# A change to a kernel

A Trainium2 kernel in raw Bass. Each change is traced through the code before it is run; then its result is given, and at the end why.

## The inputs

From the reference program:

~~~python
D_MODEL = 2048
BATCH = 1
SEQ = 256
DEPTH = 1
N_HEADS = 16
QK_NOPE_DIM = 128
QK_ROPE_DIM = 64
V_HEAD_DIM = 128
Q_LORA_RANK = 768
KV_LORA_RANK = 512
CONV_CHANNELS = D_MODEL
CONV_WIDTH = 31
CONV_PAD = CONV_WIDTH // 2
D_FF = 5632
ROPE_THETA = 10000.0
NORM_EPS = 1e-6
Q_BLOCK = 128
POS_OFFSET_MAX = 1024
COLS_CONV = 2 * CONV_CHANNELS
COLS_QDOWN = Q_LORA_RANK
COLS_KVDOWN = KV_LORA_RANK
COLS_KROPE = QK_ROPE_DIM
COLS_GATE_CONV = D_MODEL
COLS_GATE_MLA = D_MODEL
IN_COLS = COLS_CONV + COLS_QDOWN + COLS_KVDOWN + COLS_KROPE + COLS_GATE_CONV + COLS_GATE_MLA
IN_SPLITS = list(np.cumsum([COLS_CONV, COLS_QDOWN, COLS_KVDOWN, COLS_KROPE, COLS_GATE_CONV]).tolist())
kernel_name = "hybrid_conformer_mla_gated_encoder"
~~~

The reference program's inputs, by name, type and shape:

~~~text
x: float32 [1, 256, 2048]
positions: int32 [1, 256]
ffn1_norm_g: float32 [1, 2048]
ffn1_w_gate: float32 [1, 2048, 5632]
ffn1_w_up: float32 [1, 2048, 5632]
ffn1_w_down: float32 [1, 5632, 2048]
mix_norm_g: float32 [1, 2048]
w_in: float32 [1, 2048, 9536]
conv_w_dw: float32 [1, 31, 2048]
conv_b_dw: float32 [1, 2048]
conv_ln_g: float32 [1, 2048]
conv_ln_b: float32 [1, 2048]
conv_w_pw_out: float32 [1, 2048, 2048]
mla_q_norm_g: float32 [1, 768]
mla_w_uq: float32 [1, 768, 3072]
mla_kv_norm_g: float32 [1, 512]
mla_w_ukv: float32 [1, 512, 4096]
mla_w_o: float32 [1, 2048, 2048]
w_out: float32 [1, 2048, 2048]
ffn2_norm_g: float32 [1, 2048]
ffn2_w_gate: float32 [1, 2048, 5632]
ffn2_w_up: float32 [1, 2048, 5632]
ffn2_w_down: float32 [1, 5632, 2048]
final_norm_g: float32 [2048]
~~~

## The kernel

This version passes the check below. Parts that the changes do not touch are left out, as marked.

~~~python
from contextlib import ExitStack
import numpy as np
import concourse.bass as bass
from concourse import mybir
F32 = mybir.dt.float32
F32R = mybir.dt.float32r
I32 = mybir.dt.int32
ALU = mybir.AluOpType
ACT = mybir.ActivationFunctionType
AX = mybir.AxisListType
P = 128
T = 256
D = 2048
KT = D // P
# ... lines 15 to 17 left out
PAIRS = N_HEADS // 2
# ... lines 19 to 21 left out
KVT = KV_RANK // P
# ... lines 23 to 27 left out
EPS = 1e-6
WIDE = 512
DEEP = 2
SLOTS = 4
UNIT = WIDE * DEEP
AHEAD = SLOTS
# ... lines 34 to 38 left out
        self.kind, self.stage, self.i, self.width, self.deep, self.u0 = kind, stage, i, width, deep, u0
        self.n = deep // DEEP
        self.last = u0 + self.n - 1
        self.pair = 0
        self.act_before = 0
        self.dve_before = 0
# ... lines 45 to 54 left out
class Plan:
    def __init__(self):
        self.groups, self.turns, self.units = [], [], []
# ... lines 58 to 98 left out
        self.ends = {g.last: n for n, g in enumerate(self.groups)}
# ... lines 100 to 107 left out
    def add(self, kind, stage, i, width, deep):
        g = Group(kind, stage, i, width, deep, self.u)
        g.act_before, g.dve_before = self.acts, self.dves
# ... lines 111 to 129 left out
    def stage(self, name):
        return [g for g in self.groups if g.stage == name]
    def at(self, name):
        return self.stage(name)[0].u0
def encoder(nc, streams, xt_in, x_in, pos_in, gains_in, final_in, taps_in, const_in, freq_in, out):
    plan = Plan()
    groups, turns, units = plan.groups, plan.turns, plan.units
    n_units = len(units)
    H0 = plan.heads
    M0 = plan.at("mla_out")
    with ExitStack() as ctx:
        def sb(name, shape, dt=F32, stack=ctx):
            return stack.enter_context(nc.sbuf_tensor(name, shape, dt))
        def sem(name):
            return ctx.enter_context(nc.semaphore(name))
        raw = sb("raw", [P, SLOTS, UNIT])
        w_hi = sb("w_hi", [P, SLOTS, UNIT], F32R)
        w_lo = sb("w_lo", [P, SLOTS, UNIT], F32R)
        x = sb("x", [P, 2, D])
        h = sb("h", [P, KT, 2, T], F32R)
        identity = sb("identity", [P, P])
        gains = sb("gains", [P, 5 * KT + QT + KVT, 1])
        taps = sb("taps", [P, KT, TAPS + 1])
        pos_i = sb("pos_i", [P, 2], I32)
        pos_f = sb("pos_f", [P, 2])
        freq = sb("freq", [P, 2, ROPE])
        trig = sb("trig", [P, 2, 2, ROPE])
        sums = sb("sums", [P, 8, 2, 4])
# ... lines 158 to 163 stand in the diff
        rstd_ln = sb("rstd_ln", [P, 2])
        neg_mean = sb("neg_mean", [P, 2])
        row_max = sb("row_max", [P, 2, 2])
        row_sum = sb("row_sum", [P, 2, 2])
# ... lines 168 to 173 left out
        angle = sb("angle", [P, 2, 2, ROPE], F32, outs)
        laps = sb("laps", [P, 2, 2, ROPE], F32, outs)
        outs.close()
        prod = sb("prod", [P, 2, WIDE])
# ... lines 178 to 184 stand in the diff
        outs.close()
        outs = ExitStack()
        x0_squares = sb("x0_squares", [P, 2, D], F32, outs)
        sb("before_xt", [P, FT * 2 * T - KT * T - 2 * D], F32, outs)
        xt = sb("xt", [P, KT, T], F32, outs)
        outs.close()
        padded = sb("padded", [P, KT, T + 2 * PAD])
# ... lines 192 to 194 left out
        attn = sb("attn", [P, KT, 2, T], F32R, outs)
# ... lines 196 to 210 left out
        sig_mla = sb("sig_mla", [P, 2, D])
        outs = ExitStack()
        conv_tok = sb("conv_tok", [P, 2, D], F32, outs)
# ... lines 214 to 221 left out
        at = 0
        for name, n in (("ffn1", KT), ("mix", KT), ("ffn2", KT), ("ln_g", KT), ("ln_b", KT), ("q", QT), ("kv", KVT)):
            gain[name] = gains[:, at:at + n, :]
            at += n
        bank = [ctx.enter_context(nc.psum_tensor(f"bank{n}", [P, WIDE], F32)) for n in range(6)]
# ... lines 227 to 232 stand in the diff
        x_loaded = sem("x_loaded")
        small_loaded = sem("small_loaded")
        final_loaded = sem("final_loaded")
        hi_ready = sem("hi_ready")
        lo_ready = sem("lo_ready")
        unit_used = sem("unit_used")
        by_act = sem("by_act")
        by_dve = sem("by_dve")
# ... lines 241 to 244 left out
        squared = sem("squared")
        var_ready = sem("var_ready")
        root_ready = sem("root_ready")
        factor_ready = sem("factor_ready")
# ... lines 249 to 251 left out
        table_loaded = sem("table_loaded")
        xt_hi = sem("xt_hi")
        xt_lo = sem("xt_lo")
# ... lines 255 to 275 left out
        mean_ready = sem("mean_ready")
        ln_squared = sem("ln_squared")
        ln_scaled = sem("ln_scaled")
        ln_hi = sem("ln_hi")
# ... lines 280 to 285 stand in the diff
        def banks(g):
            return bank[2 * g.pair], bank[2 * g.pair + 1]
        def columns_of(g):
            return slice(WIDE * g.i, WIDE * (g.i + 1))
        def freed(g):
            return (by_act, g.act_before + 2) if g.kind in ON_ACT else (by_dve, g.dve_before + 2)
# ... lines 292 to 294 left out
        STAT = {"x0": 1, "mix": 2, "kv": 3, "q": 4, "ln": 5, "ffn2": 6, "final": 7}
        SQUARED = {"mix": 8, "kv": 10, "q": 12, "ffn2": 20, "final": 28}
        NEXT_STAT = {"ffn1_down": "mix", "w_out": "ffn2", "ffn2_down": "final"}
        FACTOR_OF = {"ffn1_up": "x0", "conv_in": "mix", "ffn2_up": "ffn2"}
        NEXT_GAIN = {"ffn1_down": "mix", "w_out": "ffn2"}
        FACTOR = {"ffn1_down": 0.5, "w_out": 1.0, "ffn2_down": 0.5}
        KV_END, Q_END = plan.stage("latents")[0].last, plan.stage("latents")[2].last
# ... lines 302 to 307 stand in the diff
        def taps_due(u):
            n = int(0.85 * max(0, min(u, QR0) - CONV0)) + max(0, u - H0 - 4)
            open_groups = sum(u >= g.last + 7 for g in plan.stage("conv_in") if g.kind == "glu")
            return min(n, TAPS * open_groups, N_TAPS)
# ... lines 312 to 319 left out
        @block.sync
        def _(sp):
            def load(u):
                stage, at, n = units[u]
# ... lines 324 to 336 stand in the diff
            sp.dma_start(pos_i[:, :], pos_in).then_inc(small_loaded, 16)
            for u in range(KT // DEEP, n_units):
                if u == plan.at("ffn2_up") + 8:
# ... lines 340 to 351 stand in the diff
                n = units[u][2]
                j = u % SLOTS
                act.wait_ge(raw_loaded[j], 16 * (u // SLOTS + 1))
                if u >= SLOTS:
                    act.wait_ge(unit_used, u + 1 - SLOTS)
                act.activation(w_hi[:, j, 0:n], raw[:, j, 0:n], ACT.Copy).then_inc(hi_ready, 1)
            def take_root(name):
                act.wait_ge(var_ready, STAT[name])
                act.activation(root[:, :], var[:, :], ACT.Sqrt).then_inc(root_ready, 1)
            squares = [0]
            def square(src, dst, acc, kept=1):
                if squares[0] > kept:
                    act.wait_ge(squared, squares[0] - kept)
                squares[0] += 1
                act.activation(dst, src, ACT.Square, accum_out=acc).then_inc(squared, 1)
            def finish(n):
                g = groups[n]
                cols = columns_of(g)
                if g.kind in ("gate", "glu_gate"):
                    func = ACT.Silu if g.kind == "gate" else ACT.Sigmoid
                    act.wait_ge(unit_used, g.last + 1)
                    act.wait_ge(by_dve, g.dve_before)
                    act.wait_ge(factor_ready, STAT[FACTOR_OF[g.stage]])
                    if squares[0]:
                        act.wait_ge(squared, squares[0])
                    for tt in range(2):
                        act.activation(opened[:, tt, :], banks(g)[tt][:, :], func,
                                       scale=rstd[:, tt:tt + 1]).then_inc(by_act, 1)
                elif g.kind in ("sig_conv", "sig_mla"):
                    dst = sig_conv if g.kind == "sig_conv" else sig_mla
                    act.wait_ge(unit_used, g.last + 1)
                    act.wait_ge(factor_ready, STAT["mix"])
                    if g.kind == "sig_mla":
                        act.wait_ge(turned, plan.k_turn + 1)
                    for tt in range(2):
                        act.activation(dst[:, tt, cols], banks(g)[tt][:, :], ACT.Sigmoid,
                                       scale=rstd[:, tt:tt + 1]).then_inc(by_act, 1)
                elif g.kind in ("resid", "final"):
                    stat = STAT[NEXT_STAT[g.stage]]
                    for tt in range(2):
                        act.wait_ge(by_dve, g.dve_before + tt + 1)
                        square(x[:, tt, cols], opened[:, tt, :], sums[:, stat, tt, g.i:g.i + 1])
                elif g.kind == "kv":
                    for tt in range(2):
                        act.wait_ge(by_dve, g.dve_before + tt + 1)
                        square(prod[:, tt, :], opened[:, tt, :], sums[:, STAT["kv"], tt, 0:1])
                elif g.kind == "q1":
                    for tt in range(2):
                        act.wait_ge(by_dve, g.dve_before + tt + 1)
                        square(cq_raw[:, tt, :], conv_squares[:, 0:Q_RANK], sums[:, STAT["q"], tt, 0:1], 0)
            def take_turns(n):
                g = groups[n]
                for b in range(g.turns):
# ... lines 405 to 411 left out
                    elif g.kind in ("resid", "kv", "q1"):
                        dst, col = {"kv": (c_kv, "kv"), "q1": (c_q, "q"), "resid": (h, NEXT_GAIN.get(g.stage))}[g.kind]
                        for r in range(2):
                            act.activation(dst[:, k + r, 0, :], pair[:, r, :], ACT.Copy,
                                           scale=gain[col][:, k + r, :]).then_inc(turn_hi, 1)
# ... lines 417 to 420 left out
            def take_late_turns():
                act.wait_ge(turned, plan.q_turn + 1)
                for r in range(2):
                    act.activation(c_q[:, 4 + r, 0, :], turned_bank[plan.q_turn % 2][:, r * T:(r + 1) * T], ACT.Copy,
                                   scale=gain["q"][:, 4 + r, :]).then_inc(turn_hi, 1)
# ... lines 426 to 431 left out
            def make_tap(n):
# ... lines 433 to 450 left out
                for r in range(4):
                    m = 4 * i + r
                    act.activation(conv_prod[made % 2][:, r, :], padded[:, m, t:t + T], ACT.Copy,
                                   scale=taps[:, m, t:t + 1]).then_inc(tap_made, 1)
# ... lines 455 to 461 left out
            def attend_scale(p):
                for j in range(2):
                    act.wait_ge(inv_ready, 2 * p + j + 1)
                    for q in range(2):
                        cols = slice(q * T, (q + 1) * T)
                        act.activation(probs[:, j, cols], probs[:, j, cols], ACT.Copy,
                                       scale=row_inv[:, j, q:q + 1]).then_inc(probs_ready, 1)
            def attend_turn(p):
                for j in range(2):
                    n = plan.probs_turn + 2 * p + j
                    act.wait_ge(turned, n + 1)
                    act.activation(probs_t[:, j, :], turned_bank[n % 2][:, :], ACT.Copy).then_inc(turn_hi, 1)
            def attend_out(p):
# ... lines 475 to 477 left out
                for j in range(2):
                    act.activation(attn[:, 2 * p + j, 0, :], out_bank[:, j * T:(j + 1) * T], ACT.Copy).then_inc(head_hi, 1)
            def keep_keys(s):
                act.wait_ge(unit_used, H0 + 4 * s + 3)
                if s:
                    act.wait_ge(scores_ready, 2 * s)
                act.activation(k_nope[:, :, :].rearrange("p j t -> p (j t)"), k_bank[:, :], ACT.Copy).then_inc(k_copied, 1)
            def keep_values(s):
                act.wait_ge(unit_used, H0 + 4 * s + 4)
                if s > 1:
                    act.wait_ge(value_summed, s - 1)
                act.activation(value[:, s % 2, :, :].rearrange("p k d -> p (k d)"), v_bank[:, :],
                               ACT.Copy).then_inc(v_copied, 1)
            def fore(n):
# ... lines 492 to 494 left out
                act.activation(conv_tok[:, tt, WIDE * i:WIDE * (i + 1)], turned_bank[t % 2][:, :], ACT.Copy,
                               accum_out=sums[:, 0, tt, i:i + 1]).then_inc(turn_hi, 1)
            def deviate(i):
                if i:
                    act.wait_ge(ln_squared, 2 * i)
                for tt in range(2):
                    act.activation(opened[:, tt, :], conv_tok[:, tt, WIDE * i:WIDE * (i + 1)], ACT.Square,
                                   bias=neg_mean[:, tt:tt + 1],
                                   accum_out=sums[:, STAT["ln"], tt, i:i + 1]).then_inc(ln_squared, 1)
            def back(n):
                t = plan.back_turn + n
                act.wait_ge(turned, t + 1)
                if n > 1:
                    act.wait_ge(ln_lo, n - 1)
                for r in range(2):
                    k = 2 * n + r
# ... lines 511 to 547 stand in the diff
                    attend_scale(s - 1)
                if (s == PAIRS + 1 and part == 0) or (2 <= s <= PAIRS and part == 1):
                    attend_out(s - 2)
                if part == 2 and 0 <= s < PAIRS:
                    keep_keys(s)
# ... lines 553 to 556 left out
                if FORE <= u - AHEAD < FORE + 8:
                    fore(u - AHEAD - FORE)
                if u == FORE + AHEAD + 9:
                    act.wait_ge(mean_ready, 1)
                    deviate(0)
                    deviate(1)
                if u == FORE + AHEAD + 10:
                    deviate(2)
                    deviate(3)
                if u == FORE + AHEAD + 11:
# ... lines 567 to 579 stand in the diff
                fixed_hi, fixed_lo = fixed
                moving_hi, moving_lo = moving
                pe.matmul(dst, fixed_hi, moving_hi, start=first, stop=False)
                pe.matmul(dst, fixed_hi, moving_lo, start=False, stop=False)
                return pe.matmul(dst, fixed_lo, moving_hi, start=False, stop=last)
            def turn(n, src, first_column):
                if n > 1:
                    pe.wait_ge(*turn_freed(n - 2))
                for r in range(2):
                    for tt in range(2):
                        c = first_column + r * P
                        last = pe.transpose(turned_bank[n % 2][:, r * T + tt * P:r * T + (tt + 1) * P],
                                            src[:, tt, c:c + P], identity[:, :])
                last.then_inc(turned, 1)
            def turn_group(n):
                g = groups[n]
                if n == 1:
                    pe.wait_ge(small_loaded, 64)
                if g.kind in ("up", "glu", "resid"):
                    pe.wait_ge(by_dve, g.dve_before + 2)
# ... lines 600 to 611 left out
            def late_turns():
# ... lines 613 to 617 left out
                for tt in range(2):
                    last = pe.transpose(turned_bank[n % 2][:, tt * P:(tt + 1) * P],
                                        k_rot[:, tt, :, :].rearrange("p d c -> p (d c)"), identity[:, :])
                last.then_inc(turned, 1)
# ... lines 622 to 628 left out
            def wait_banks(n):
# ... lines 630 to 639 left out
                elif n > 2:
                    pe.wait_ge(*freed(groups[n - 3]))
            def wait_stationary(g, k):
                if g.stage == "ffn1_up":
                    pe.wait_ge(xt_lo, k + 2)
                elif g.stage in ("ffn1_down", "ffn2_down"):
                    pe.wait_ge(turn_lo, low_turned(g.stage[:4] + "_up", ("up",), k))
                elif g.stage == "conv_in":
                    pe.wait_ge(turn_lo, low_turned("ffn1_down", ("resid",), k))
                elif g.stage == "q_rope":
                    t = turns[plan.q_turn]
                    pe.wait_ge(turn_lo, t.lo_before + t.lo)
                elif g.stage == "mla_out":
                    pe.wait_ge(head_lo, k + 2)
                elif g.stage == "conv_out":
                    pe.wait_ge(ln_lo, k // 2 + 1)
                elif g.stage == "w_out":
                    pe.wait_ge(turn_lo, low_turned("conv_out", ("merge",), k))
                elif g.stage == "ffn2_up":
                    pe.wait_ge(turn_lo, low_turned("w_out", ("resid",), k))
# ... lines 660 to 676 stand in the diff
                g = plan.stage("q_rope")[p // 4]
                pe.wait_ge(turn_hi, turns[g.turn + p % 4 // 2].hi_before + 1)
                if p:
                    pe.wait_ge(exp_ready, 4 * p)
                else:
                    pe.wait_ge(*freed(groups[plan.first_mla - 3]))
                for j in range(2):
                    for q in range(2):
                        cols = slice(q * P, (q + 1) * P)
                        dst = scores[j][:, q * T:(q + 1) * T]
                        pe.matmul(dst, q_nope[:, j, cols], k_nope[:, j, :], start=True, stop=False)
                        last = pe.matmul(dst, q_rope[:, p, 0, cols], k_rope[:, j, :], start=False, stop=True)
                    last.then_inc(scores_ready, 1)
            def attend_turn(p):
                for j in range(2):
# ... lines 692 to 694 left out
                    for q in range(2):
                        for k in range(2):
                            last = pe.transpose(turned_bank[n % 2][:, k * T + q * P:k * T + (q + 1) * P],
                                                probs[:, j, q * T + k * P:q * T + (k + 1) * P], identity[:, :])
                    last.then_inc(turned, 1)
            def attend_values(p):
# ... lines 701 to 704 left out
                else:
                    pe.wait_ge(*freed(groups[plan.first_mla - 1]))
                t = turns[plan.probs_turn + 2 * p + 1]
                pe.wait_ge(turn_hi, t.hi_before + 1)
                for j in range(2):
                    for k in range(2):
                        last = pe.matmul(out_bank[:, j * T:(j + 1) * T], value[:, p % 2, k, j * P:(j + 1) * P],
                                         probs_t[:, j, k * T:(k + 1) * T], start=(k == 0), stop=(k == 1))
                last.then_inc(value_summed, 1)
            def block_of(u, k):
                cols = slice(k * P, (k + 1) * P)
                return w_hi[:, u % SLOTS, cols], w_lo[:, u % SLOTS, cols]
            def head_pair(s):
# ... lines 718 to 720 left out
                pe.wait_ge(q_copied, s) if s else pe.wait_ge(*freed(groups[plan.first_mla - 2]))
                for j in range(2):
                    pe.wait_ge(lo_ready, u + j + 1)
                    for k in range(QT):
                        last = multiply(q_bank[:, j * T:(j + 1) * T], block_of(u + j, k),
                                        (c_q[:, k, 0, :], c_q[:, k, 1, :]), k == 0, k == QT - 1)
                    last.then_inc(unit_used, 1)
# ... lines 728 to 731 left out
                pe.wait_ge(lo_ready, u + 3)
                pe.wait_ge(k_copied, s) if s else pe.wait_ge(*freed(groups[plan.first_mla - 2]))
                for j in range(2):
                    for k in range(KVT):
                        last = multiply(k_bank[:, j * T:(j + 1) * T], block_of(u + 2, KVT * j + k),
                                        (c_kv[:, k, 0, :], c_kv[:, k, 1, :]), k == 0, k == KVT - 1)
                last.then_inc(unit_used, 1)
                pe.wait_ge(lo_ready, u + 4)
                pe.wait_ge(v_copied, s) if s else pe.wait_ge(*freed(groups[plan.first_mla - 1]))
                slot = (u + 3) % SLOTS
                for tt in range(2):
                    tokens = slice(tt * P, (tt + 1) * P)
                    for k in range(KVT):
                        cols = slice(2 * P * k, 2 * P * (k + 1))
                        last = multiply(v_bank[:, tt * T:(tt + 1) * T], (c_kv[:, k, 0, tokens], c_kv[:, k, 1, tokens]),
                                        (w_hi[:, slot, cols], w_lo[:, slot, cols]), k == 0, k == KVT - 1)
                last.then_inc(unit_used, 1)
# ... lines 749 to 753 left out
            def fore(n):
# ... lines 755 to 758 left out
                for r in range(4):
                    last = pe.transpose(turned_bank[t % 2][:, r * P:(r + 1) * P],
                                        conv[:, 4 * i + r, tt * P:(tt + 1) * P], identity[:, :])
                last.then_inc(turned, 1)
            def back(n):
# ... lines 764 to 770 stand in the diff
                    continue
                if u == M0:
                    attend_scores(PAIRS - 1)
                if u in plan.starts:
                    wait_banks(plan.starts[u])
                    g = groups[plan.starts[u]]
                wide_unit(u, g)
                turn_after(u)
                if u == Q_END + LATE_TURN_AFTER:
# ... lines 780 to 784 left out
                if u == M0 + 4:
                    attend_values(PAIRS - 1)
                if FORE <= u < FORE + 8:
                    fore(u - FORE)
# ... lines 789 to 794 stand in the diff
            def linked(ins):
                st[0] += 1
                ins.then_inc(stat_step, 1)
                dve.wait_ge(stat_step, st[0])
            def split_unit(u):
                n, j = units[u][2], u % SLOTS
                dve.wait_ge(hi_ready, u + 1)
                dve.tensor_tensor(w_lo[:, j, 0:n], raw[:, j, 0:n], w_hi[:, j, 0:n], ALU.subtract).then_inc(lo_ready, 1)
            def variance(name, parts, dim):
                stat = STAT[name]
                if name == "x0":
                    dve.wait_ge(x0_squared, 2)
                elif name == "ln":
                    dve.wait_ge(ln_squared, 8)
                else:
                    dve.wait_ge(squared, SQUARED[name])
                src = sums[:, stat, :, 0]
                if parts > 1:
                    linked(dve.tensor_reduce(total[:, :], sums[:, stat, :, 0:parts], AX.X, ALU.add))
                    src = total[:, :]
                dve.tensor_scalar(var[:, :], src, 1.0 / dim, EPS, ALU.mult, ALU.add).then_inc(var_ready, 1)
            def factor(name, dst):
                n = STAT[name]
                dve.wait_ge(var_ready, n)
                dve.wait_ge(root_ready, n)
                linked(dve.reciprocal(dst[:, :], root[:, :]))
                linked(dve.tensor_tensor(root[:, :], dst[:, :], dst[:, :], ALU.mult))
                linked(dve.tensor_tensor(root[:, :], root[:, :], var[:, :], ALU.mult))
                linked(dve.tensor_scalar(root[:, :], root[:, :], -0.5, 1.5, ALU.mult, ALU.add))
                dve.tensor_tensor(dst[:, :], dst[:, :], root[:, :], ALU.mult).then_inc(factor_ready, 1)
                dve.wait_ge(factor_ready, n)
# ... lines 826 to 830 left out
            def finish(n):
# ... lines 832 to 834 left out
                b, cols = banks(g), columns_of(g)
                dve.wait_ge(unit_used, g.last + 1)
                if g.kind in ("up", "glu"):
                    prod_free(g)
                    dve.wait_ge(by_act, groups[n - 1].act_before + 2)
                    for tt in range(2):
                        dve.scalar_tensor_tensor(out=prod[:, tt, :], in0=b[tt][:, :], scalar=rstd[:, tt:tt + 1],
                                                 in1=opened[:, tt, :], op0=ALU.mult, op1=ALU.mult).then_inc(by_dve, 1)
                elif g.kind in ("resid", "final"):
                    if g.stage == "ffn1_down" and g.i == 0:
                        dve.wait_ge(x_loaded, 64)
# ... lines 846 to 962 left out
            def take_tap(n):
# ... lines 964 to 975 left out
                for r in range(4):
                    m = 4 * i + r
                    dve.scalar_tensor_tensor(out=conv_acc[:, r, :], in0=padded[:, m, t:t + T], scalar=taps[:, m, t:t + 1],
                                             in1=conv_acc[:, r, :], op0=ALU.mult, op1=ALU.add).then_inc(tap_done, 1)
            def attend_max(p):
                for j in range(2):
# ... lines 982 to 985 left out
                    dve.tensor_scalar(row_max[:, j, :], row_inv[:, j, :], -SOFTMAX_SCALE, None,
                                      ALU.mult).then_inc(max_ready, 1)
            def attend_inv(p):
                for j in range(2):
                    dve.wait_ge(exp_ready, 4 * p + 2 * j + 2)
                    dve.reciprocal(row_inv[:, j, :], row_sum[:, j, :]).then_inc(inv_ready, 1)
            def keep_queries(s):
                dve.wait_ge(unit_used, H0 + 4 * s + 2)
                if s:
                    dve.wait_ge(scores_ready, 2 * s)
                dve.tensor_scalar(q_nope[:, :, :].rearrange("p j t -> p (j t)"), q_bank[:, :], 1.0, None,
                                  ALU.mult).then_inc(q_copied, 1)
            def split_heads(p):
                dve.wait_ge(head_hi, 2 * p + 2)
                for j in range(2):
                    dve.tensor_tensor(attn[:, 2 * p + j, 1, :], out_bank[:, j * T:(j + 1) * T], attn[:, 2 * p + j, 0, :],
                                      ALU.subtract).then_inc(head_lo, 1)
            def mean_of_channels():
                last = turns[plan.fore_turn + 7]
                dve.wait_ge(turn_hi, last.hi_before + 1)
                linked(dve.tensor_reduce(total[:, :], sums[:, 0, :, :], AX.X, ALU.add))
                dve.tensor_scalar(neg_mean[:, :], total[:, :], -1.0 / D, None, ALU.mult).then_inc(mean_ready, 1)
            def scale_channels():
                dve.wait_ge(mean_ready, 1)
                for i in range(4):
                    for tt in range(2):
                        part = conv_tok[:, tt, WIDE * i:WIDE * (i + 1)]
                        dve.tensor_scalar(part, part, neg_mean[:, tt:tt + 1], rstd_ln[:, tt:tt + 1], ALU.add,
                                          ALU.mult).then_inc(ln_scaled, 1)
            def split_channels(n):
# ... lines 1016 to 1018 left out
                dve.tensor_scalar(h[:, 2 * n:2 * n + 2, 0, :], two, 1.0, None, ALU.mult).then_inc(ln_hi, 1)
                dve.wait_ge(ln_hi, n + 1)
                dve.tensor_tensor(h[:, 2 * n:2 * n + 2, 1, :], two, h[:, 2 * n:2 * n + 2, 0, :],
                                  ALU.subtract).then_inc(ln_lo, 1)
            dve.memset(total[:, :], 0.0).then_inc(table_input, 1)
            dve.wait_ge(gains_loaded, 16)
            for u in range(n_units):
                s, part = (u - H0) // 4 - 1, (u - H0) % 4
                if u < KT // DEEP:
                    for k in range(DEEP * u, DEEP * (u + 1)):
# ... lines 1029 to 1046 stand in the diff
                if u == D1 + 46:
                    reduced_angles()
                if u == MIX_END + 3:
                    clear_once()
                for name, end, parts, dim, dst in (("mix", MIX_END, 4, D, rstd), ("kv", KV_END, 1, KV_RANK, rstd_kv),
                                                   ("q", Q_END, 1, Q_RANK, rstd_q), ("ffn2", FFN2_END, 4, D, rstd)):
                    if u == end + AHEAD:
                        variance(name, parts, dim)
                    if u == end + AHEAD + 1:
                        factor(name, dst)
                if u == KV_END + AHEAD + 1:
                    for tt in range(2):
                        dve.tensor_scalar(prod[:, tt, :], prod[:, tt, :], rstd_kv[:, tt:tt + 1], None,
                                          ALU.mult).then_inc(scaled, 1)
                if u == Q_END + AHEAD:
                    rotate_keys()
                if u == Q_END + AHEAD + 1:
                    for tt in range(2):
                        dve.tensor_scalar(cq_raw[:, tt, :], cq_raw[:, tt, :], rstd_q[:, tt:tt + 1], None,
                                          ALU.mult).then_inc(scaled, 1)
# ... lines 1067 to 1074 left out
                if u == FORE + AHEAD + 8:
                    mean_of_channels()
                if u == FORE + AHEAD + 11:
                    variance("ln", 4, D)
                if u == FORE + AHEAD + 12:
                    factor("ln", rstd_ln)
                    scale_channels()
                if BACK <= u - AHEAD < BACK + 8:
                    split_channels(u - AHEAD - BACK)
                for g in plan.stage("ffn2_down")[:3]:
                    if u == g.last + 8:
                        dve.wait_ge(final_loaded, 16)
                        dve.wait_ge(squared, SQUARED["ffn2"] + 2 * (g.i + 1))
                        for tt in range(2):
# ... lines 1089 to 1104 stand in the diff
def column_groups(*weights):
    cuts = range(0, weights[0].shape[1], WIDE)
    return np.concatenate([units_of(w[:, c:c + WIDE]) for c in cuts for w in weights], 0)
def padded_to(units, n):
    out = np.zeros(units.shape[:2] + (n,), units.dtype)
    out[:, :, :units.shape[2]] = units
    return out
def head_units(w_uq, w_ukv):
    q = w_uq.reshape(QT, P, PAIRS, 2, HEAD_DIM)[..., :P]
    kv = w_ukv.reshape(KVT, P, PAIRS, 2, 2 * P)
# ... lines 1115 to 1117 left out
    out[:, 2] = kv[..., :P].transpose(2, 1, 3, 0, 4).reshape(PAIRS, P, 2 * KVT * P)
    out[:, 3] = kv[..., P:].transpose(2, 1, 0, 3, 4).reshape(PAIRS, P, 2 * KVT * P)
# ... lines 1120 to 1122 left out
def kernel(**inputs):
# ... lines 1124 to 1150 left out
    tokens = a["x"][0]
# ... lines 1152 to 1179 left out
~~~

## The check

Each version is built for the chip and then run in the instruction-level simulator with its race detector on. The run must end, and the outputs must be finite and agree with the reference within bounds. A version can fail by a data race, a semaphore race, a deadlock, NaN or inf, wrong values, a read of memory that it has not written, or a refusal by the build. The simulator fills memory that was never written with NaN and refuses most reads of bytes that still belong to an earlier tile. The race detector takes semaphore waits and drains, with what follows from them, as order. Queue order serves between TensorE's matmuls and transposes, except in the row-tile case below; on another engine it does not order a compute instruction's write after an earlier compute instruction's read, whatever the distance. It also counts as data races, when nothing orders them, two engines on one PSUM bank and 32-partition quadrant, reads included; two matmuls from different row tiles of one tiling mode into one bank and quadrant; and two Pool instructions in which different Q7 cores both read or both write the same 16 partitions, the cores being counted from each operand's start partition. A wait on an engine's compute instruction covers its earlier compute instructions. Most reads of SBUF or PSUM bytes last written under another tensor's name are refused, padding included.

## Change 1, to the kernel above

~~~diff
--- before.py
+++ after.py
@@ -158,6 +158,7 @@
         total = sb("total", [P, 2])
         var = sb("var", [P, 2])
         root = sb("root", [P, 2])
+        table = sb("table", [P, 2])
         rstd = sb("rstd", [P, 2])
         rstd_kv = sb("rstd_kv", [P, 2])
         rstd_q = sb("rstd_q", [P, 2])
@@ -178,7 +179,7 @@
         opened = sb("opened", [P, 2, WIDE])
         conv_squares = opened[:, :, :].rearrange("p a b -> p (a b)")
         active = prod[:, :, :].rearrange("p a (b t) -> p (a b) t", b=2)
-        sb("before_hidden", [P, 248])
+        sb("before_hidden", [P, 246])
         outs = ExitStack()
         hidden = sb("hidden", [P, FT, 2, T], F32R, outs)
         final_gain = sb("final_gain", [P, D], F32, outs)
@@ -227,6 +228,9 @@
         turned_bank = [ctx.enter_context(nc.psum_tensor(f"turned{n}", [P, WIDE], F32)) for n in range(2)]
         q_bank, k_bank, v_bank, out_bank = bank[0], bank[1], bank[2], bank[3]
         scores = bank[4:6]
+        first_loaded = sem("first_loaded")
+        first_hi = sem("first_hi")
+        first_lo = sem("first_lo")
         raw_loaded = [sem(f"raw_loaded{j}") for j in range(SLOTS)]
         xt_loaded = [sem(f"xt_loaded{j}") for j in range(KT // DEEP)]
         gains_loaded = sem("gains_loaded")
@@ -280,6 +284,7 @@
         ln_lo = sem("ln_lo")
         merge_ready = sem("merge_ready")
         gained = sem("gained")
+        first_tile_done = sem("first_tile_done")
         out_by_dve = sem("out_by_dve")
         out_by_act = sem("out_by_act")
         stored = sem("stored")
@@ -302,6 +307,10 @@
         MIX_END = plan.stage("ffn1_down")[-1].last
         FFN2_END = plan.stage("w_out")[-1].last
         D1 = plan.at("ffn1_down")
+        TAIL = n_units - SLOTS
+        HALF = D // 2
+        BY_DVE = 1216
+        X0_AT, OPEN_AT = 12, 16
         FORE, BACK = M0 + 6, M0 + 21
         CONV0, QR0 = plan.at("conv_in") + 22, plan.at("q_rope")
         N_TAPS = 4 * TAPS
@@ -324,13 +333,17 @@
                 if u >= SLOTS:
                     sp.wait_ge(lo_ready, u + 1 - SLOTS)
                 sp.dma_start(raw[:, u % SLOTS, 0:n], streams[stage][at, :, 0:n]).then_inc(raw_loaded[u % SLOTS], 16)
+            def load_xt(u):
+                k = slice(DEEP * u, DEEP * (u + 1))
+                sp.dma_start(xt[:, k, :], xt_in[:, k, :]).then_inc(xt_loaded[u], 16)
+            stage, at, n = units[0]
+            sp.dma_start(raw[:, 0, 0:WIDE], streams[stage][at, :, 0:WIDE]).then_inc(first_loaded, 16)
+            load_xt(0)
             sp.dma_start(gains[:, :, :], gains_in).then_inc(gains_loaded, 16)
-            for u in range(KT // DEEP):
-                sp.dma_start(xt[:, DEEP * u:DEEP * (u + 1), :], xt_in[:, DEEP * u:DEEP * (u + 1), :]).then_inc(xt_loaded[u], 16)
+            sp.dma_start(raw[:, 0, WIDE:n], streams[stage][at, :, WIDE:n]).then_inc(raw_loaded[0], 16)
+            for u in range(1, KT // DEEP):
+                load_xt(u)
                 load(u)
-                if u >= 4:
-                    cols = slice(WIDE * (u - 4), WIDE * (u - 3))
-                    sp.dma_start(x[:, :, cols], x_in[:, :, cols]).then_inc(x_loaded, 16)
             sp.dma_start(identity[:, :], const_in).then_inc(small_loaded, 16)
             sp.dma_start(taps[:, :, :], taps_in).then_inc(small_loaded, 16)
             sp.dma_start(freq[:, :, :], freq_in).then_inc(small_loaded, 16)
@@ -340,12 +353,18 @@
                     sp.wait_ge(unit_used, plan.at("ffn2_up"))
                     sp.dma_start(final_gain[:, :], final_in).then_inc(final_loaded, 16)
                 load(u)
-            for n in range(4):
-                sp.wait_ge(out_by_dve, n + 1)
-                sp.wait_ge(out_by_act, n + 1)
-                cols = slice(WIDE * n, WIDE * (n + 1))
-                sp.dma_start(out[:, :, cols], x[:, :, cols]).then_inc(stored, 16)
-            sp.wait_ge(stored, 64)
+                if X0_AT - 4 <= u < X0_AT:
+                    cols = slice(WIDE * (u - X0_AT + 4), WIDE * (u - X0_AT + 5))
+                    sp.dma_start(x[:, :, cols], x_in[:, :, cols]).then_inc(x_loaded, 16)
+            sp.wait_ge(out_by_dve, 1)
+            sp.dma_start(out[:, 0, 0:HALF], x[:, 0, 0:HALF]).then_inc(stored, 16)
+            sp.wait_ge(out_by_act, 1)
+            sp.dma_start(out[:, 0, HALF:D], x[:, 0, HALF:D]).then_inc(stored, 16)
+            for n in range(2):
+                cols = slice(BY_DVE // 2 * n, BY_DVE // 2 * (n + 1))
+                sp.wait_ge(out_by_dve, n + 2)
+                sp.dma_start(out[:, 1, cols], x[:, 1, cols]).then_inc(stored, 16)
+            sp.wait_ge(stored, 80)
         @block.scalar
         def _(act):
             def round_unit(u):
@@ -511,37 +530,46 @@
                     act.activation(active[:, k % 4, :], turned_bank[t % 2][:, r * T:(r + 1) * T], ACT.Silu,
                                    scale=gain["ln_g"][:, k, :], bias=gain["ln_b"][:, k, :]).then_inc(turn_hi, 1)
             act.wait_ge(table_input, 1)
-            act.activation(root[:, :], total[:, :], ACT.Copy).then_inc(table_loaded, 1)
-            act.wait_ge(gains_loaded, 16)
+            act.activation(table[:, :], total[:, :], ACT.Copy).then_inc(table_loaded, 1)
             for u in range(n_units):
                 s, part = (u - H0) // 4 - 1, (u - H0) % 4
                 if part == 0 and 1 <= s <= PAIRS:
                     attend_exp(s - 1)
+                if u == 0:
+                    act.wait_ge(first_loaded, 16)
+                    act.activation(w_hi[:, 0, 0:WIDE], raw[:, 0, 0:WIDE], ACT.Copy).then_inc(first_hi, 1)
+                    act.wait_ge(gains_loaded, 16)
                 if u < KT // DEEP:
                     act.wait_ge(xt_loaded[u], 16)
                     for k in range(DEEP * u, DEEP * (u + 1)):
                         act.activation(h[:, k, 0, :], xt[:, k, :], ACT.Copy, scale=gain["ffn1"][:, k, :]).then_inc(xt_hi, 1)
-                round_unit(u)
-                if u - AHEAD + 1 in plan.ends:
+                if u == 0:
+                    act.wait_ge(raw_loaded[0], 16)
+                    act.activation(w_hi[:, 0, WIDE:UNIT], raw[:, 0, WIDE:UNIT], ACT.Copy).then_inc(hi_ready, 1)
+                else:
+                    round_unit(u)
+                if u == OPEN_AT:
+                    finish(0)
+                elif u - AHEAD + 1 in plan.ends and plan.ends[u - AHEAD + 1]:
                     finish(plan.ends[u - AHEAD + 1])
                 if u - AHEAD in plan.turn_at:
                     take_turns(plan.turn_at[u - AHEAD])
                 if u - AHEAD == Q_END + LATE_TURN_AFTER:
                     take_late_turns()
-                if u == 9:
-                    take_root("x0")
-                if u in (7, 8):
+                if u in (X0_AT, X0_AT + 1):
                     act.wait_ge(x_loaded, 64)
-                    tt = u - 7
+                    tt = u - X0_AT
                     act.activation(x0_squares[:, tt, :], x[:, tt, :], ACT.Square,
                                    accum_out=sums[:, STAT["x0"], tt, 0:1]).then_inc(x0_squared, 1)
+                if u == X0_AT + 2:
+                    take_root("x0")
+                for name, end in (("mix", MIX_END), ("kv", KV_END), ("q", Q_END), ("ffn2", FFN2_END)):
+                    if u == end + AHEAD:
+                        take_root(name)
                 if u == D1 + 60:
                     act.wait_ge(angle_ready, 1)
                     act.activation(trig[:, :, :, :].rearrange("p a b c -> p (a b c)"),
                                    trig[:, :, :, :].rearrange("p a b c -> p (a b c)"), ACT.Sin).then_inc(trig_ready, 1)
-                for name, end in (("mix", MIX_END), ("kv", KV_END), ("q", Q_END), ("ffn2", FFN2_END)):
-                    if u == end + AHEAD:
-                        take_root(name)
                 for n in range(taps_due(u), taps_due(u + 1)):
                     make_tap(n)
                 if part == 0 and 1 <= s <= PAIRS:
@@ -567,13 +595,22 @@
                     take_root("ln")
                 if BACK <= u - AHEAD < BACK + 8:
                     back(u - AHEAD - BACK)
-            finish(plan.ends[n_units - 1])
-            take_root("final")
-            act.wait_ge(factor_ready, STAT["final"])
-            act.wait_ge(gained, 8)
-            for n in range(4):
-                act.activation(x[:, 1, WIDE * n:WIDE * (n + 1)], x[:, 1, WIDE * n:WIDE * (n + 1)], ACT.Copy,
-                               scale=rstd[:, 1:2]).then_inc(out_by_act, 1)
+                if u == n_units - SLOTS:
+                    act.wait_ge(table_loaded, 1)
+                    act.wait_ge(small_loaded, 64)
+                    act.activation(table[:, :], identity[:, 0:2], ACT.Sqrt).then_inc(table_loaded, 1)
+            g = groups[-1]
+            for tt in range(2):
+                act.wait_ge(by_dve, g.dve_before + tt + 1)
+                square(x0_squares[:, tt, 0:WIDE], x[:, tt, columns_of(g)], sums[:, STAT["final"], tt, g.i:g.i + 1])
+                act.wait_ge(var_ready, STAT["final"] + tt)
+                act.activation(root[:, tt:tt + 1], var[:, tt:tt + 1], ACT.Sqrt).then_inc(root_ready, 1)
+                act.wait_ge(factor_ready, STAT["final"] + tt)
+                act.wait_ge(gained, 7 + tt)
+                cols = slice((HALF, BY_DVE)[tt], D)
+                act.activation(x[:, tt, cols], x[:, tt, cols], ACT.Copy, scale=rstd[:, tt:tt + 1]).then_inc(out_by_act, 1)
+            act.wait_ge(out_by_act, 2)
+            act.dma_start(out[:, 1, BY_DVE:D], x[:, 1, BY_DVE:D]).then_inc(stored, 16)
         @block.tensor
         def _(pe):
             def multiply(dst, fixed, moving, first, last):
@@ -660,17 +697,37 @@
             def wide_unit(u, g):
                 fixed = STATIONARY[g.stage]
                 slot, w = u % SLOTS, g.width
-                pe.wait_ge(lo_ready, u + 1)
-                if g is plan.stage(g.stage)[0]:
-                    wait_stationary(g, DEEP * (u - g.u0))
+                if u:
+                    pe.wait_ge(lo_ready, u + 1)
+                    if g is plan.stage(g.stage)[0]:
+                        wait_stationary(g, DEEP * (u - g.u0))
                 for r in range(DEEP):
                     k = DEEP * (u - g.u0) + r
+                    if u == 0:
+                        pe.wait_ge(first_lo if r == 0 else lo_ready, 1)
+                        pe.wait_ge(xt_lo, r + 1)
                     moving = w_hi[:, slot, r * w:(r + 1) * w], w_lo[:, slot, r * w:(r + 1) * w]
                     for tt in range(2):
                         tokens = slice(tt * P, (tt + 1) * P)
                         last = multiply(banks(g)[tt][:, 0:w], (fixed[:, k, 0, tokens], fixed[:, k, 1, tokens]), moving,
                                         k == 0, k == g.deep - 1)
                 last.then_inc(unit_used, 1)
+            def last_units():
+                g = groups[-1]
+                for tt in range(2):
+                    tokens = slice(tt * P, (tt + 1) * P)
+                    for u in range(TAIL, n_units):
+                        if tt == 0:
+                            pe.wait_ge(lo_ready, u + 1)
+                        for r in range(DEEP):
+                            k = DEEP * (u - g.u0) + r
+                            cols = slice(r * WIDE, (r + 1) * WIDE)
+                            last = multiply(banks(g)[tt][:, :], (hidden[:, k, 0, tokens], hidden[:, k, 1, tokens]),
+                                            (w_hi[:, u % SLOTS, cols], w_lo[:, u % SLOTS, cols]), False, k == g.deep - 1)
+                        if tt == 1:
+                            last.then_inc(unit_used, 1)
+                    if tt == 0:
+                        last.then_inc(first_tile_done, 1)
             def attend_scores(p):
                 pe.wait_ge(q_copied, p + 1)
                 pe.wait_ge(k_copied, p + 1)
@@ -764,7 +821,7 @@
                 pe.wait_ge(ln_scaled, 2 * (n // 2 + 1))
                 turn(plan.back_turn + n, conv_tok, 2 * P * n)
             u = 0
-            while u < n_units:
+            while u < TAIL:
                 if H0 <= u < M0:
                     head_pair((u - H0) // 4)
                     u += 4
@@ -789,6 +846,7 @@
                 if BACK <= u < BACK + 8:
                     back(u - BACK)
                 u += 1
+            last_units()
         @block.vector
         def _(dve):
             st = [0]
@@ -1029,18 +1087,27 @@
                         dve.wait_ge(xt_hi, k + 1)
                         dve.scalar_tensor_tensor(out=h[:, k, 1, :], in0=xt[:, k, :], scalar=gain["ffn1"][:, k, :],
                                                  in1=h[:, k, 0, :], op0=ALU.mult, op1=ALU.subtract).then_inc(xt_lo, 1)
+                        if k == 0:
+                            dve.wait_ge(first_hi, 1)
+                            dve.tensor_tensor(w_lo[:, 0, 0:WIDE], raw[:, 0, 0:WIDE], w_hi[:, 0, 0:WIDE],
+                                              ALU.subtract).then_inc(first_lo, 1)
                 if part == 0 and 1 <= s <= PAIRS:
                     attend_max(s - 1)
-                split_unit(u)
+                if u == 0:
+                    dve.wait_ge(hi_ready, 1)
+                    dve.tensor_tensor(w_lo[:, 0, WIDE:UNIT], raw[:, 0, WIDE:UNIT], w_hi[:, 0, WIDE:UNIT],
+                                      ALU.subtract).then_inc(lo_ready, 1)
+                else:
+                    split_unit(u)
                 if u - AHEAD + 1 in plan.ends:
                     finish(plan.ends[u - AHEAD + 1])
                 if u - AHEAD in plan.turn_at:
                     take_turns(plan.turn_at[u - AHEAD])
                 if u - AHEAD == Q_END + LATE_TURN_AFTER:
                     take_late_turns()
-                if u == 8:
+                if u == X0_AT + 2:
                     variance("x0", 1, D)
-                if u == 9:
+                if u == X0_AT + 3:
                     factor("x0", rstd)
                 if u == D1 + 40:
                     laps_of_angles()
@@ -1089,16 +1156,27 @@
                             part_of_x = x[:, tt, columns_of(g)]
                             dve.tensor_tensor(part_of_x, part_of_x, final_gain[:, columns_of(g)], ALU.mult).then_inc(gained, 1)
             g = groups[-1]
-            finish(plan.ends[n_units - 1])
-            variance("final", 4, D)
             for tt in range(2):
+                n = STAT["final"] + tt
+                one = slice(tt, tt + 1)
+                dve.wait_ge(*((first_tile_done, 1), (unit_used, n_units))[tt])
                 part_of_x = x[:, tt, columns_of(g)]
+                dve.scalar_tensor_tensor(out=part_of_x, in0=banks(g)[tt][:, :], scalar=FACTOR[g.stage], in1=part_of_x,
+                                         op0=ALU.mult, op1=ALU.add).then_inc(by_dve, 1)
+                dve.wait_ge(squared, SQUARED["final"] - 1 + tt)
+                linked(dve.tensor_reduce(total[:, one], sums[:, STAT["final"], tt, :], AX.X, ALU.add))
+                dve.tensor_scalar(var[:, one], total[:, one], 1.0 / D, EPS, ALU.mult, ALU.add).then_inc(var_ready, 1)
                 dve.tensor_tensor(part_of_x, part_of_x, final_gain[:, columns_of(g)], ALU.mult).then_inc(gained, 1)
-            factor("final", rstd)
-            dve.wait_ge(gained, 8)
-            for n in range(4):
-                part_of_x = x[:, 0, WIDE * n:WIDE * (n + 1)]
-                dve.tensor_scalar(part_of_x, part_of_x, rstd[:, 0:1], None, ALU.mult).then_inc(out_by_dve, 1)
+                dve.wait_ge(root_ready, n)
+                linked(dve.reciprocal(rstd[:, one], root[:, one]))
+                linked(dve.tensor_tensor(root[:, one], rstd[:, one], rstd[:, one], ALU.mult))
+                linked(dve.tensor_tensor(root[:, one], root[:, one], var[:, one], ALU.mult))
+                linked(dve.tensor_scalar(root[:, one], root[:, one], -0.5, 1.5, ALU.mult, ALU.add))
+                dve.tensor_tensor(rstd[:, one], rstd[:, one], root[:, one], ALU.mult).then_inc(factor_ready, 1)
+                dve.wait_ge(factor_ready, n)
+                dve.wait_ge(gained, 7 + tt)
+                for cols in ((slice(0, HALF),), (slice(0, BY_DVE // 2), slice(BY_DVE // 2, BY_DVE)))[tt]:
+                    dve.tensor_scalar(x[:, tt, cols], x[:, tt, cols], rstd[:, one], None, ALU.mult).then_inc(out_by_dve, 1)
 def units_of(w):
     k, width = w.shape
     return w.reshape(k // (DEEP * P), DEEP, P, width).transpose(0, 2, 1, 3).reshape(-1, P, DEEP * width)
~~~

### Trace

1. Hunks, in order.
- New SBUF tensor `table` [P, 2]; `before_hidden` goes from 248 to 246 columns.
- New semaphores `first_loaded`, `first_hi`, `first_lo`, `first_tile_done`.
- Constants `TAIL`, `HALF` = 1024, `BY_DVE` = 1216, `X0_AT` = 12, `OPEN_AT` = 16.
- SP: unit 0 is loaded in two halves; the `x` loads move to u = 8..11; four stores, then `stored` >= 80.
- ACT loop: the table warm-up writes `table`; unit 0 is rounded in halves; `finish(0)` moves to u = 16; the x0 squares move to u = 12, 13 and the root to u = 14; the `take_root` loop moves up; a Sqrt into `table` at u = n_units - 4.
- ACT tail: per token tile a square, root and scale, then one store from the ACT queue.
- PE: own waits for u = 0; `last_units` for the last four units; the loop stops at `TAIL`.
- DVE: unit 0 is split in halves; x0 variance at u = 14, factor at u = 15; the tail runs per token tile.

2. Layout. `table` adds 8 bytes and the filler loses 8. `table` is written by the Copy, then by the Sqrt behind `act.wait_ge(table_loaded, 1)`; `identity` is covered by `small_loaded` >= 64. No printed line reads `table`. The old Copy wrote `root`; `factor` reads `root` only after `root_ready`, which `take_root` raises on its own write.

3. Unit 0. `raw_loaded[0]` still gets one 16 for unit 0, so `round_unit(4)` needs 32 as before. `hi_ready` and `lo_ready` still get one step each. Is the first half of `raw[:, 0]` free when `load(4)` overwrites it? SP waits `lo_ready` >= 1. That DVE instruction follows the first-half subtract on the same engine, and it waited `hi_ready` >= 1, which covers both ACT copies. For PE, r = 0 waits `first_lo` and `xt_lo` >= 1, which covers `w_hi`, `w_lo` columns 0:512 and `h[:, 0]`; r = 1 waits `lo_ready` >= 1 and `xt_lo` >= 2. The `gains_loaded` wait on ACT still precedes the first use of `gain["ffn1"]`.

4. `x` loads. The second SP loop starts at u = KT // DEEP = 8, so u = 8..11 give columns 0:512 up to 1536:2048, and `x_loaded` reaches 64. `load(11)` needs `lo_ready` >= 8, which no x0 step blocks. ACT waits for 64 at u = 12.

5. Does `x0_squares` meet a live tensor? It shares its start with `hidden`, and `xt` lies at the far end. `hidden` is first written by the turns of group 1, at u - AHEAD in `turn_at`. Group 1 ends at unit 15 and its `finish` runs at u = 18, later than the squares at 12 and 13, which `variance("x0")` awaits through `x0_squared` >= 2.

6. Can the x0 chain deadlock? ACT at u = 14 runs `round_unit(14)`, then `take_root("x0")` waits `var_ready` >= 1. DVE at u = 14 needs `hi_ready` >= 15, already issued, and `x0_squared` >= 2, raised at u = 13. DVE at u = 15 waits `root_ready` >= 1 and raises `factor_ready`. ACT's `finish(0)` at u = 16 needs `factor_ready` >= 1 and `unit_used` >= 8, both reachable. `round_unit(16)` needs `unit_used` >= 13, inside group 1; `wait_banks` shows only `n > 2` waiting on `groups[n - 3]`. DVE also calls `finish(0)` at u = 11; the printed branches do not act on a gate group, and the head of that function is left out. DVE's `finish(1)` at u = 18 waits `by_act` >= 2, raised at u = 16. The `elif` skips only group 0, and u = 16 maps to unit 13, which ends no group of eight units.

7. PE tail. ffn2_down has deep = 44, so 22 units per group, and `TAIL` = u0 + 18 gives k = 36..43 with `start` False onto the sums that `wide_unit` opened. Each tile has its own bank, and `stop` falls on k = 43. All four units sit in the four slots together. `round_unit(n_units - 1)` needs `unit_used` >= n_units - 4 = `TAIL`, which `wide_unit` delivers. `unit_used` ends at n_units, and no matmul carries more than one increment. DVE reads `banks(g)[0]` after `first_tile_done` while PE writes only `banks(g)[1]`, a different bank.

8. Tail counts. Three earlier final groups give `squared` = 26 and `gained` = 6. The two tail squares give 27 and 28, matching `SQUARED["final"] - 1 + tt`. `var_ready`, `root_ready` and `factor_ready` step from 6 to 7 and 8; `gained` goes to 7 and 8. `out_by_dve` counts 1, 2, 3 and `out_by_act` 1, 2. Five stores give 80, and they cover tile 0 as 0:1024 and 1024:2048, tile 1 as 0:608, 608:1216 and 1216:2048.

9. Tail order on `x`. The residual write follows `unit_used` or `first_tile_done`. ACT's square waits `by_dve`. The in-place gain multiply follows `squared` >= 27 + tt, which covers both the square's read and the residual write. The scales wait `gained` >= 7 + tt and `factor_ready`. ACT and DVE columns are disjoint, and each store waits for its writer.

10. Statistics on DVE. `total`, `var`, `root` and `rstd` are sliced by `one`, so the tiles do not overlap. `root_ready` >= n covers the `var` write, since ACT waited `var_ready` before the Sqrt. The Newton steps are `linked`. Is `root` free for ACT's write? The last earlier use is `factor("ffn2")`, which ACT awaited through `factor_ready` in the ffn2 gates. The write to `rstd[:, one]` follows its last readers, the ffn2_up `finish` calls, through `root_ready`, `by_dve` and the PE waits on `turn_lo`.

11. The tail squares write `x0_squares[:, tt, 0:WIDE]`, bytes that `hidden` holds: floats 0..511 are `hidden[:, 0]`, floats 2048..2559 are `hidden[:, 4]`. Does anything read them later as `hidden`? The remaining matmuls read k = 36..43 only. PE's reads of k = 0 and 4 precede `first_tile_done`, which ACT inherits through `by_dve`. Does the write hit `final_gain`? That tensor is declared after `hidden` in the same open stack, so it starts at FT * 2 * T = 22528 floats, beyond 2560. With `kept=1` the two squares are unordered, but their outputs and accumulators are disjoint.

12. `stored` receives increments from two queues, and the only wait is for the full 80. The Trainium skill, in "DMA: Bandwidth & Descriptors", warns about intermediate counts on a shared semaphore; no such wait exists here. The waits `out_by_dve` >= 2, 3 each count one engine's instructions.

13. No step found a fault in the printed lines. The riskiest new access is the tail square into `x0_squares` over `hidden`, closed by `act.wait_ge(by_dve, g.dve_before + tt + 1)` behind `first_tile_done`. The head of DVE's `finish` and part of `wait_banks` are left out. The forecast is a pass.

Verdict before the run: it passes the check (chance of passing: 77 in 100).

### Result

The version read memory that it had not written, or went out of bounds.

~~~text
RuntimeError: Attempt to read data for sbuf tensor x0_squares (id: 40) accessed memory that's potentially conflicting with
  - hidden (line 142, 
~~~

## Trying a fix

The message, cut after "hidden (line 142,", reports a read under the name `x0_squares` of bytes that conflict with `hidden`. The helper is `square(src, dst, acc, kept=1)` and issues `act.activation(dst, src, ACT.Square, ...)`. The new tail calls `square(x0_squares[:, tt, 0:WIDE], x[:, tt, columns_of(g)], ...)`, so the scratch is the source and `x` the destination. By then `hidden` has been written over the x0 squares of u = 12 and 13. Step 11 took that call for a write. Even if the read were allowed, `x` would be overwritten. A repair must square `x` into scratch. Swapping the operands alone could do; `opened[:, tt, :]` is chosen because earlier final groups use it and it keeps clear of `hidden`. The other printed calls have the right order.

~~~diff
--- before.py
+++ after.py
@@ -603,5 +603,5 @@
             for tt in range(2):
                 act.wait_ge(by_dve, g.dve_before + tt + 1)
-                square(x0_squares[:, tt, 0:WIDE], x[:, tt, columns_of(g)], sums[:, STAT["final"], tt, g.i:g.i + 1])
+                square(x[:, tt, columns_of(g)], opened[:, tt, :], sums[:, STAT["final"], tt, g.i:g.i + 1])
                 act.wait_ge(var_ready, STAT["final"] + tt)
                 act.activation(root[:, tt:tt + 1], var[:, tt:tt + 1], ACT.Sqrt).then_inc(root_ready, 1)
~~~

The square now reads the residual sum behind `by_dve` and leaves `x` intact. No tail access touches bytes of `hidden` under another name. Reuse of `opened` is ordered: with `kept=1` the two calls wait for `squared` >= 25 and 26, which cover the preceding writes of the same halves. Counts and space stay unchanged. The remaining risk is a second fault in the rewritten tail or in left-out lines that this early refusal hid. Chance of passing: 86 in 100.

The patched version passed the check.

The run confirms that the patched version passes the check (it was not run on a chip). The patch cures the fault: the last residual is squared into scratch, and `x` keeps its values. It adds no wait and gives up no part of the change; it puts `x` in the source's place and takes `opened` instead of `x0_squares` as scratch. The forecast's worry about a second fault behind the refusal did not come true. The simple operand swap that the try mentions was not run.

## Why change 1 failed

The rule is the check's: most reads of SBUF or PSUM bytes last written under another tensor's name are refused, this one included. Before the change, `x0_squares` stood in the printed lines only as a destination, and `finish` passed `x` first to `square`.

The code settles that a chip would be harmed too (not run): the last group's 512 columns of `x` would hold squares of `hidden`, and the final sum of squares would be wrong.

The trace in hindsight. Step 11 went wrong in its first words: "The tail squares write `x0_squares[:, tt, 0:WIDE]`". It never matched the call to `def square(src, dst, acc, kept=1)`. The printed call in `finish`, `square(x[:, tt, cols], opened[:, tt, :], ...)`, shows `x` in first place. The step's offsets were right and it had the overlap with `hidden`, but it tested a write after reads instead of a read under another name.

Step 9 repeats the error with "the square's read" of `x`, which is a write in the failing version. Step 13 closes the access with the `by_dve` wait, which gives order but does not change the name under which the bytes were written.

Step 11's "the two squares are unordered" is also false. Between them ACT waits for `var_ready` >= 7, which DVE raises after `squared` >= 27. Step 6 also miscounts, without bearing on the failure: group 0 ends at unit 7, so `u - AHEAD + 1 in plan.ends` has DVE call `finish(0)` at u = 10, not u = 11.

To carry over. When a change adds a call to a local helper that wraps an engine instruction, match each argument to the helper's signature before deciding what is read and what is written. If the source is a tensor that shares its bytes with another, find which name wrote them last.
